# A change to a kernel

A Trainium2 kernel in Tile. Each change is traced through the code before it is run; then its result is given, and at the end why.

## The inputs

From the reference program:

~~~python
D_MODEL = 1024
BATCH = 1
SEQ = 256
DEPTH = 2
CHUNK = 64
HEAD_DIM = 64
N_HEADS = D_MODEL // HEAD_DIM
DECAY_LORA = 64
AAA_LORA = 64
GATE_LORA = 128
GN_EPS = 64e-5
RMS_EPS = 1e-6
Q_BLOCK = 128
D_FF = 3584
N_EXPERTS = 8
TOP_K = 2
MOE_ROW_BLOCK = 256
N_A = (DEPTH + 1) // 2
N_B = DEPTH // 2
kernel_name = 'hybrid_rwkv7_fox_moe_trunk'
_drawn_inputs = setup_inputs
def setup_inputs(seed: int = 0) -> dict:
    key = jax.random.key(seed)
    ks = iter(jax.random.split(key, 40))
    f32 = jnp.float32
    D, H, N, F, E = D_MODEL, N_HEADS, HEAD_DIM, D_FF, N_EXPERTS
    nrm = lambda shape, s: jax.random.normal(next(ks), shape, f32) * s
    uni = lambda shape, lo, hi: jax.random.uniform(next(ks), shape, f32, lo, hi)
    return {
        'x': nrm((BATCH, SEQ, D), 1.0),
        'norm_g': 1.0 + nrm((DEPTH, 2, D), 0.02),
        'final_g': 1.0 + nrm((D,), 0.02),
        'rwkv_mu': uni((N_A, 6, D), 0.0, 1.0),
        'rwkv_w_rkv': nrm((N_A, 3, D, D), D ** -0.5),
        'rwkv_w0': uni((N_A, D), -5.0, 1.0),
        'rwkv_w1': nrm((N_A, D, DECAY_LORA), D ** -0.5),
        'rwkv_w2': nrm((N_A, DECAY_LORA, D), 0.5 * DECAY_LORA ** -0.5),
        'rwkv_a0': nrm((N_A, D), 0.1),
        'rwkv_a1': nrm((N_A, D, AAA_LORA), D ** -0.5),
        'rwkv_a2': nrm((N_A, AAA_LORA, D), 0.5 * AAA_LORA ** -0.5),
        'rwkv_g1': nrm((N_A, D, GATE_LORA), D ** -0.5),
        'rwkv_g2': nrm((N_A, GATE_LORA, D), GATE_LORA ** -0.5),
        'rwkv_k_k': 0.85 + nrm((N_A, D), 0.02),
        'rwkv_k_a': 1.0 + nrm((N_A, D), 0.02),
        'rwkv_r_k': nrm((N_A, H, N), 0.1),
        'rwkv_gn_g': 1.0 + nrm((N_A, D), 0.02),
        'rwkv_gn_b': nrm((N_A, D), 0.02),
        'rwkv_w_o': nrm((N_A, D, D), D ** -0.5),
        'fox_w_in': nrm((N_B, D, 4 * D + H), D ** -0.5),
        'fox_b_f': uni((N_B, H), 1.0, 4.0),
        'fox_q_gain': 1.0 + nrm((N_B, N), 0.02),
        'fox_k_gain': 1.0 + nrm((N_B, N), 0.02),
        'fox_w_o': nrm((N_B, D, D), D ** -0.5),
        'ffn_w_gu': nrm((N_A, D, 2 * F), D ** -0.5),
        'ffn_w_down': nrm((N_A, F, D), F ** -0.5),
        'moe_w_router': nrm((N_B, D, E), D ** -0.5),
        'moe_w_gu': nrm((N_B, E, D, 2 * F), D ** -0.5),
        'moe_w_down': nrm((N_B, E, F, D), F ** -0.5),
    }
def setup_inputs(seed=0):
    import zlib
    import numpy as np
    out = dict(_drawn_inputs(seed))
    spreads = {}
    factors = {'final_g': 2.779,
     'rwkv_k_k': 3.128,
     'rwkv_gn_b': 3.929,
     'fox_q_gain': 8.0,
     'fox_k_gain': 4.17}
    for name, (base, spread) in spreads.items():
        noise = np.random.default_rng([zlib.crc32(name.encode()), seed]).standard_normal(out[name].shape)
        drawn = base * np.exp(spread * noise) if base else spread * noise
        out[name] = __import__('jax').numpy.asarray(drawn.astype(out[name].dtype))
    for name, factor in factors.items():
        out[name] = (out[name] * factor).astype(out[name].dtype)
    return out
~~~

## The kernel

This version passes the check below. Parts that the changes do not touch are left out, as marked.

~~~python
import math
from contextlib import ExitStack
import numpy as np
import concourse.bass as bass
import concourse.tile as tile
from concourse import mybir
from concourse._compat import with_exitstack
F32 = mybir.dt.float32
F32R = mybir.dt.float32r
I32 = mybir.dt.int32
AF = mybir.ActivationFunctionType
ALU = mybir.AluOpType
# ... lines 13 to 15 left out
D = 1024
# ... lines 17 to 20 left out
E = 8
KB = D // 128
# ... lines 23 to 38 left out
    after={'v': 'r'},
# ... lines 40 to 56 left out
for _n, _w in (("ident", 128), ("tri_in", 128), ("tri_ex", 128), ("gmask", 128), ("cind", 2), ("odd16", 1),
# ... lines 58 to 64 left out
def make_consts():
# ... lines 66 to 71 left out
    same = (p // 64) == (j // 64)
    put("ident", p == j)
# ... lines 74 to 91 left out
def tile_trunk(ctx: ExitStack, tc: tile.TileContext, x, norm_g, final_g, mu, w_rkv, w0, w1, w2, a0, a1, a2,
               g1, g2, k_k, k_a, r_k, gn_g, gn_b, w_o, f_w_in, f_bf, f_qg, f_kg, f_wo, ff_gu, ff_dn,
               m_wr, m_gu, m_dn, cst, out, stages=("rwkv", "ffn", "fox", "moe", "fin")):
    nc = tc.nc
    cpool = ctx.enter_context(tc.tile_pool(name="cpool", bufs=1))
    spool = ctx.enter_context(tc.tile_pool(name="spool", bufs=2))
    psum = ctx.enter_context(tc.tile_pool(name="psum", bufs=8, space=PSUM))
    dpool = ctx.enter_context(tc.tile_pool(name="dpool", bufs=1, space=DRAM))
    def ps(name="ps"):
        return psum.tile([128, 512], F32, name=name, tag="ps")
    res = [cpool.tile([128, D], F32, name=f"res{t}") for t in range(2)]
    nc.sync.dma_start(res[0], x[0, 0:128, :])
# ... lines 104 to 108 left out
    def cc(n, lo=0, hi=None, parts=slice(0, 128)):
        a, b = _C[n]
        for rng, t in ctile.items():
            if rng[0] <= a and b <= rng[1]:
                return t[parts, a - rng[0] + lo:(b if hi is None else a + hi) - rng[0]]
        raise KeyError(n)
    nc.sync.dma_start(res[1], x[0, 128:256, :])
    load_consts(cpool, C_RWKV)
    ident = cc("ident")
# ... lines 118 to 121 left out
    NV = 12
    vstack = ExitStack()
    vstack.enter_context(tc.using_default_side("right"))
    vrow = vstack.enter_context(tc.tile_pool(name="vrowp", bufs=1)).tile([NV, D], F32, name="vrow")
# ... lines 126 to 129 left out
    vt = cpool.tile([128, KB, NV], F32, name="vt")
    pv = ps("pv")
    for k in range(KB):
        nc.tensor.transpose(pv[:, k * NV:(k + 1) * NV], vrow[:, k * 128:(k + 1) * 128], ident[:NV, :NV])
    nc.vector.tensor_copy(vt, pv[:, :KB * NV].rearrange("p (k v) -> p k v", v=NV))
    vstack.close()
    def vcol(row, k):
        return vt[:, k, row:row + 1]
    kpn = lambda w: w.rearrange("(k p) n -> p k n", p=128)
    class Weights:
# ... lines 140 to 144 left out
        def load(self):
            while self.free and self.nd < len(self.specs):
# ... lines 147 to 150 left out
                self.raw.append((t, pool))
# ... lines 152 to 161 left out
        def split_next(self):
# ... lines 163 to 165 left out
            self.out.append(hl)
            self.nsp += 1
            if pool is not self.once:
                self.free.append(pool)
# ... lines 170 to 175 left out
            return self.out.pop(0)
    def split(src, hi, lo):
        nc.scalar.copy(hi, src)
        nc.vector.tensor_tensor(lo, src, hi.bitcast(F32), ALU.subtract)
    def mm3(o, lh, ll, rh, rl, first, last):
        nc.tensor.matmul(o, lh, rh, start=first, stop=False)
        nc.tensor.matmul(o, lh, rl, start=False, stop=False)
        nc.tensor.matmul(o, ll, rh, start=False, stop=last)
    def mm3s(o, wh, wl, xh, xl, first, last):
        nc.tensor.matmul(o, wh, xh, start=first, stop=False)
        nc.tensor.matmul(o, wh, xl, start=False, stop=False)
        nc.tensor.matmul(o, wl, xh, start=False, stop=last)
    def rms_stats(t):
        ss = spool.tile([128, 2], F32, name="ss", tag="ss", bufs=4)
        for i in range(2):
            nc.scalar.activation(ps("junk"), res[t][:, i * 512:(i + 1) * 512], AF.Square, accum_out=ss[:, i:i + 1])
        rs = spool.tile([128, 1], F32, name="rs", tag="rs", bufs=4)
        nc.vector.tensor_scalar(rs, ss[:, 1:2], 1.0 / D, RMS_EPS, ALU.mult, ALU.add)
        nc.scalar.activation(rs, ss[:, 0:1], AF.Sqrt, bias=rs, scale=1.0 / D)
        nc.vector.reciprocal(rs, rs)
        return rs
    def rms_T(uT, grow, t):
        n = KB // len(uT)
        rs = rms_stats(t)
        for hf in range(2):
            xn = spool.tile([128, 512], F32, name="xn", tag="xn")
            nc.scalar.activation(xn, res[t][:, hf * 512:(hf + 1) * 512], AF.Copy, scale=rs)
            p = ps("ptr")
            for j in range(4):
                nc.tensor.transpose(p[:, j * 128:(j + 1) * 128], xn[:, j * 128:(j + 1) * 128], ident)
            for i in range(4 // n):
                k = hf * 4 + i * n
                nc.vector.tensor_tensor(
                    uT[k // n][:, :, t * 128:(t + 1) * 128],
                    p[:, i * n * 128:(i + 1) * n * 128].rearrange("p (j t) -> p j t", t=128),
                    vt[:, k:k + n, grow:grow + 1].to_broadcast([128, n, 128]), ALU.mult)
    class Norm:
        def __init__(self, grow, u32, uh=None, ul=None):
            self.grow, self.u32, self.uh, self.ul = grow, u32, uh, ul
            self.rs, self.ss, self.late = [None] * 2, {}, []
        def stat(self, t, hf):
            if hf == 0 and t not in self.ss:
                self.ss[t] = spool.tile([128, 2], F32, name="ss", tag="ss", bufs=4)
            nc.scalar.activation(ps("junk"), res[t][:, hf * 512:(hf + 1) * 512], AF.Square,
                                 accum_out=self.ss[t][:, hf:hf + 1])
        def scale(self, t):
            if self.rs[t] is None:
                self.rs[t] = spool.tile([128, 1], F32, name="rs", tag="rs", bufs=4)
            rs, ss = self.rs[t], self.ss[t]
            nc.vector.tensor_scalar(rs, ss[:, 1:2], 1.0 / D, RMS_EPS, ALU.mult, ALU.add)
            nc.scalar.activation(rs, ss[:, 0:1], AF.Sqrt, bias=rs, scale=1.0 / D)
            nc.vector.reciprocal(rs, rs)
        def rows(self, t, hf):
            ts = slice(t * 128, (t + 1) * 128)
            p = ps("ptr")
            for j in range(4):
                k = hf * 4 + j
                nc.tensor.transpose(p[:, j * 128:(j + 1) * 128], res[t][:, k * 128:(k + 1) * 128], ident)
            u = self.u32[hf][:, :, ts]
            nc.vector.tensor_tensor(u, p.rearrange("p (j t) -> p j t", t=128),
                                    vt[:, hf * 4:hf * 4 + 4, self.grow:self.grow + 1].to_broadcast([128, 4, 128]),
                                    ALU.mult)
            if self.uh is not None:
                split(u, self.uh[hf][:, :, ts], self.ul[hf][:, :, ts])
        def added(self, t, hf):
            self.flush()
            self.late.append((t, hf))
        def flush(self):
            for t, hf in self.late:
                with tc.high_priority(offset=AHEAD):
                    self.rows(t, hf)
                    self.stat(t, hf)
                    if hf == 1:
                        self.scale(t)
            self.late = []
        def all(self):
            for t in range(2):
                for hf in range(2):
                    self.added(t, hf)
            self.flush()
        def across(self, pool):
            p = ps("prs")
            for t in range(2):
                nc.tensor.matmul(p[:, t * 128:(t + 1) * 128], self.rs[t].to_broadcast([128, 128]), ident,
                                 start=True, stop=True)
            rsb = pool.tile([128, T], F32, name="rsb")
            nc.vector.tensor_copy(rsb, p[:, 0:T])
            return rsb
# ... lines 264 to 266 left out
    def add_res(t, nh, p):
        cs = slice(nh * 512, (nh + 1) * 512)
        with tc.high_priority(offset=AHEAD):
            nc.vector.tensor_tensor(res[t][:, cs], res[t][:, cs], p, ALU.add)
    def out_proj_part(pw, W, k0, a, lhs, norm=None):
        ws = [W.get() for _ in range(2)]
        for t in range(2):
            for nh in range(2):
# ... lines 275 to 277 left out
                if k0 + a == KB:
                    add_res(t, nh, pw[t][nh])
                    norm.added(t, nh)
# ... lines 281 to 287 left out
    def ffn_specs():
        sp = []
        for c in range(7):
            for gu in range(2):
                for kh in range(2):
                    n0 = gu * F + c * 512
                    sp.append((kpn(ff_gu[0])[:, kh * 4:kh * 4 + 4, n0:n0 + 512], (4, 512)))
        return sp + [(dn_view(ff_dn[0])[c], (2, D)) for c in range(14)]
    def fox_specs():
# ... lines 297 to 299 left out
        for c in range(4):
            n0 = 3 * D + c * 256
            sp.append((kpn(f_w_in[0])[:, :, n0:n0 + 256], (8, 256)))
        return sp + op_specs(f_wo[0], 4)
    CH = [(0, 1024), (1024, 1024), (2048, 1024), (3072, 512)]
    def expert_specs(wg, wd):
        sp = []
        for n0, w in CH:
            a = 2048 // w
            for gu in range(2):
                for i in range(KB // a):
                    sp.append((kpn(wg)[:, i * a:(i + 1) * a, gu * F + n0:gu * F + n0 + w], (a, w)))
        dn = dn_view(wd)
        return sp + [(dn[c], (2, D)) for c in range(14)]
    def rwkv():
        es = ExitStack()
        qpool = es.enter_context(tc.tile_pool(name="rq", bufs=8))
        xpool = es.enter_context(tc.tile_pool(name="rx", bufs=2))
        mpool = es.enter_context(tc.tile_pool(name="rm", bufs=2))
        wsp = es.enter_context(tc.tile_pool(name="rws", bufs=OPT["sb"]))
        upool = es.enter_context(tc.tile_pool(name="ru", bufs=OPT["nu"]))
        lpool = es.enter_context(tc.tile_pool(name="rl", bufs=2))
        wraw = es.enter_context(tc.tile_pool(name="rwr", bufs=4))
        U2 = lambda shape, name, dt=F32: upool.tile(shape, dt, name=name, tag="u")
        h3 = lambda a: a.rearrange("p (h d) -> p h d", d=HD)
        half = lambda c: slice(64 * (c % 2), 64 * (c % 2) + 64)
# ... lines 326 to 332 left out
        def free(n, kind):
            stock[kind].extend([now[0]] * n)
# ... lines 335 to 338 left out
        def weave(parts):
# ... lines 340 to 353 left out
            while live:
                best = None
                for it in list(live):
                    while it[3] is not None and it[3][0] in "WBUQ":
# ... lines 358 to 370 left out
                    if it[3] is None:
# ... lines 372 to 381 left out
                    if best is None or t < best[0] - OPT["slack"]:
                        best = t, it
                if best is None:
                    assert it[3] is None, ["no part can go on", {k: len(v) for k, v in stock.items()},
# ... lines 386 to 395 left out
                else:
                    end = t + (pe_cost(t, cost, 1.0 if weight is None else weight) if eng == "P" else cost)
# ... lines 398 to 408 left out
        hw = lpool.tile([65, T], F32, name="hw", bufs=1)
        ha = lpool.tile([65, T], F32, name="ha", bufs=1)
        hg = lpool.tile([128, T], F32, name="hg", bufs=1)
        nc.gpsimd.memset(hw[64:65, :], 1.0)
        nc.gpsimd.memset(ha[64:65, :], 1.0)
        def lora_w(parts, name):
            w = qpool.tile([128, KB, 128], F32, name=name, tag="Q")
            wm = qpool.tile([128, KB, 128], F32, name=name + "m", tag="Q")
            for src, n, c0, m in parts:
                nc.scalar.dma_start(w[:, :, c0:c0 + m], kpn(src))
                nc.vector.tensor_tensor(wm[:, :, c0:c0 + m], w[:, :, c0:c0 + m],
                                        vt[:, :, 4 + n:5 + n].to_broadcast([128, KB, m]), ALU.mult)
# ... lines 421 to 432 left out
        def lora_wa():
            yield "B", 1
            p = []
            yield from lora1(lwa, p.append)
# ... lines 437 to 443 left out
        def lora_g():
# ... lines 445 to 447 left out
            yield from lora1(lg, p.append)
# ... lines 449 to 512 left out
        def weights():
            ns = []
            for i, key in enumerate(wkey):
# ... lines 516 to 522 left out
                ns.append(i)
# ... lines 524 to 532 left out
        def mm(o, x, w, first, last):
            if w[1] is None:
# ... lines 535 to 539 left out
        def project():
            for n, (key, nh) in enumerate(OPT["proj"]):
                yield "B", 2
                pp = [ps("pp") for _ in range(2)]
                for i in range(4):
                    yield "W", ("w", n * 4 + i), ("x", key, i)
                    x = xs[key, i]
                    for t in range(2):
                        yield "P", 1.72 if x[1] is None else 1.3
                        for j in range(2):
                            sl = (slice(None), j, slice(t * 128, t * 128 + 128))
                            mm(pp[t], [None if a is None else a[sl] for a in x],
                               [None if a is None else a[:, j, :] for a in wts[n * 4 + i]],
# ... lines 553 to 556 left out
                    if last(2, "x", key, i) and (key != "k" or i % 2 == 1):
                        free(1 if x[1] is None else 2, "Q" if key == "k" else "U")
# ... lines 559 to 580 left out
        def bonus(nh, t):
# ... lines 582 to 584 left out
            nc.gpsimd.tensor_tensor(h3(v), h3(v), bsum[nh, t][:, :, None].to_broadcast([128, 8, HD]), ALU.mult)
# ... lines 586 to 591 left out
        def decay_w(nh):
# ... lines 593 to 595 left out
            cs = slice(nh * 512, (nh + 1) * 512)
            w2s, a2s = U2([65, 512], "w2s"), U2([65, 512], "a2s")
            yield "D", (0.4, 0.05, 0.4, 0.05, 0.73, 0.73, 0.73)
            nc.scalar.dma_start(w2s[0:64, :], w2[0][:, cs])
            nc.scalar.dma_start(w2s[64:65, :], w0[:, cs])
            nc.scalar.dma_start(a2s[0:64, :], a2[0][:, cs])
            nc.scalar.dma_start(a2s[64:65, :], a0[:, cs])
# ... lines 603 to 606 left out
            Mab[nh] = mpool.tile([64, 4, 8, 64], F32, name="Mab")
            nhc[nh] = w2s, a2s, kkb, kab, rkb
            mark("dw", nh)
        def operands(nh, t):
# ... lines 611 to 613 left out
            ts = slice(t * 128, (t + 1) * 128)
# ... lines 615 to 649 left out
            nc.scalar.activation(sq, kk, AF.Square)
# ... lines 651 to 664 left out
            nc.vector.tensor_tensor(h3(kk), h3(kk), rn[:, :, None].to_broadcast([128, 8, HD]), ALU.mult)
# ... lines 666 to 696 left out
            bsum[nh, t] = lpool.tile([128, 8], F32, name="bs", tag=f"bs{nh}{t}", bufs=1)
# ... lines 698 to 700 left out
        def transposed(nh, t, src, o):
# ... lines 702 to 704 left out
            for j in range(4):
                js = slice(j * 128, (j + 1) * 128)
                nc.tensor.transpose(pa[:, js], src[:, js], ident)
# ... lines 708 to 713 left out
        def bkt(nh, t):
            yield "W", ("BK", nh, t)
            for c in (2 * t, 2 * t + 1):
# ... lines 717 to 719 left out
                for j in range(4):
                    js = slice(j * 128, (j + 1) * 128)
                    nc.tensor.transpose(pb[:, js], BK[nh, c][:, js], ident)
# ... lines 723 to 729 left out
        def grams(nh, t):
            for c in (2 * t, 2 * t + 1):
# ... lines 732 to 734 left out
                for par in range(2):
# ... lines 736 to 743 left out
                    h4 = slice(par * 4, par * 4 + 4)
                    for r0, t0, t1, dst in ((0, 0, 64, Mab[nh][:, c, h4, :]), (0, 64, 128, Mrb[nh, c][:, h4, :]),
                                            (64, 0, 128, q[64:128, :, c % 2, :])):
                        yield "V", cost_v(4 * (t1 - t0))
                        mk = cc("gmask", t0, t1, parts=slice(r0, r0 + 64))
                        nc.vector.tensor_tensor(dst, pg3[r0:r0 + 64, :, t0:t1],
                                                mk[:, None, :].to_broadcast([64, 4, t1 - t0]), ALU.mult)
# ... lines 751 to 753 left out
        def solve(nh):
# ... lines 755 to 757 left out
            rows = lambda b: slice(32 * b, 32 * b + 32)
# ... lines 759 to 767 left out
            pr = [slice(0, 64), slice(64, 128)]
# ... lines 769 to 774 left out
            for s in range(1, 31):
                n, w = (s + 1) // 2, 31 - s
                yield "V", 0.25 + 2 * n * w / 960
                tm = lpool.tile([128, 128], F32, name="tm", tag="tm", bufs=2)
                tm = tm[:, 0:n * w].rearrange("p (a b) -> p a b", b=w)
                nc.vector.tensor_tensor(tm, W[:, 0:n, s:s + 1].to_broadcast([128, n, w]),
                                        U[:, s:s + 1, s + 1:32].to_broadcast([128, n, w]), ALU.mult)
# ... lines 782 to 797 left out
            for hf in range(2):
                hq = slice(16 * hf, 16 * hf + 16)
# ... lines 800 to 808 left out
                for j in range(16):
                    nc.tensor.matmul(pB[0:32, j * 32:(j + 1) * 32], m2[rows(0), 16 * hf + j, rows(1)], x11[:, j, :],
# ... lines 811 to 814 left out
                for j in range(16):
                    nc.tensor.matmul(pW[0:32, j * 32:(j + 1) * 32], bsb[:, j, :], w22[:, 16 * hf + j, :],
# ... lines 817 to 821 left out
                for c in (2 * hf, 2 * hf + 1):
                    mark("solve", nh, c)
        def chain(nh, par):
            g3 = lambda a: h3(a)[:, par:8:2, :]
            yield "W", ("v", nh)
            for c in range(4):
# ... lines 828 to 837 left out
                PCb = PC[nh][:, par:8:2, c:c + 1].to_broadcast([64, 4, 64])
# ... lines 839 to 844 left out
                if c < 3:
                    yield "G", cost_g(256), "i"
                    sp = lpool.tile([64, 4, 64], F32, name="sp", tag="sp", bufs=3)
                    nc.gpsimd.tensor_tensor(sp, g3(v)[0:64], PCb, ALU.mult)
                yield "A", cost_a(256)
                rh = lpool.tile([64, 256], F32, name="rh", tag="rh", bufs=3)
# ... lines 851 to 858 left out
                if c < 3:
# ... lines 860 to 866 left out
                    tmp = lpool.tile([64, 4, 64], F32, name="st", tag="st", bufs=2)
# ... lines 868 to 880 left out
        def gates(nh):
# ... lines 882 to 902 left out
        def finish(nh, t):
            yield "W", ("chain", nh, 0, 2 * t + 1), ("chain", nh, 1, 2 * t + 1), ("gate", nh), ("bonus", nh, t)
            y = yt[nh, t]
            yield "U", 4
            st = lpool.tile([128, 16], F32, name="gst", tag="gst", bufs=3)
            mean, rstd = st[:, 0:8], st[:, 8:16]
            yield "V", 2 * cost_v(512) + 0.07
            nc.vector.tensor_reduce(mean, h3(y), AX.X, ALU.add)
            nc.vector.tensor_scalar(mean, mean, 1.0 / HD, None, ALU.mult)
            nc.vector.tensor_tensor(h3(y), h3(y), mean[:, :, None].to_broadcast([128, 8, HD]), ALU.subtract)
            yield "A", cost_a(512)
            sq = U2([128, 512], "ysq")
            nc.scalar.activation(sq, y, AF.Square)
            yield "V", cost_v(512), "i"
            nc.vector.tensor_tensor(y, y, gnb[nh], ALU.mult)
            yield "V", cost_v(512)
            nc.vector.tensor_reduce(rstd, h3(sq), AX.X, ALU.add)
            yield "A", 0.2, "q"
            nc.scalar.activation(rstd, rstd, AF.Sqrt, bias=epsr[:, 0:1], scale=1.0 / HD)
            yield "V", 0.07 + 2 * cost_v(512)
            nc.vector.reciprocal(rstd, rstd)
            nc.vector.tensor_tensor(h3(y), h3(y), rstd[:, :, None].to_broadcast([128, 8, HD]), ALU.mult)
            nc.vector.tensor_tensor(y, y, vsb[nh, t], ALU.add)
            yield "B", 1
            yield "P", 0.44
            p = ps("pz")
            ts = slice(t * 128, (t + 1) * 128)
            for j in range(4):
                nc.tensor.transpose(p[:, j * 128:(j + 1) * 128], y[:, j * 128:(j + 1) * 128], ident)
            yield "V", 0.85
            z = U2([128, 4, 128], "z")
            for j in range(4):
                nc.vector.scalar_tensor_tensor(z[:, j, :], p[:, j * 128:(j + 1) * 128], vcol(10, nh * 4 + j),
                                               gT[nh, j // 2][:, j % 2, ts], ALU.add, ALU.mult)
            free(1, "B")
            zh[nh, t] = U2([128, 4, 128], f"zh{nh}{t}", F32R)
            zl[nh, t] = U2([128, 4, 128], f"zl{nh}{t}", F32R)
            yield "A", cost_a(512)
            nc.scalar.copy(zh[nh, t], z)
            yield "V", cost_v(512)
            nc.vector.tensor_tensor(zl[nh, t], z, zh[nh, t].bitcast(F32), ALU.subtract)
            free(6 if last(2, "fin", nh) else 4, "U")
            mark("fin", nh, t)
        def outp():
            pw = None
            n = len(wkey) - 8
            for i in range(0, 8, 2):
                if i % 4 == 0:
                    yield "W", ("fin", i // 4, 0), ("fin", i // 4, 1)
                if pw is None:
# ... lines 953 to 972 left out
        parts = dict(c00=chain(0, 0), c01=chain(0, 1), c10=chain(1, 0), c11=chain(1, 1), s0=solve(0), s1=solve(1),
                     d=diff(), h=lora_wa(), hg=lora_g(), xk=mixed("k", 1), xr=mixed("r", 0), xv=mixed("v", 2),
                     w=weights(), L=loads(), F=project(), ev=evacuate(), O=outp(),
                     g0=gates(0), g1=gates(1), D0=decay_w(0), D1=decay_w(1))
        for nh in range(2):
            for t in range(2):
                parts.update({f"o{nh}{t}": operands(nh, t), f"b{nh}{t}": bkt(nh, t), f"m{nh}{t}": grams(nh, t),
                              f"f{nh}{t}": finish(nh, t), f"v{nh}{t}": bonus(nh, t)})
# ... lines 981 to 984 left out
    def ffn(W, npool, next_norm):
        es = ExitStack()
        pool = es.enter_context(tc.tile_pool(name="ff", bufs=1, reuse_waits="tile"))
        W.split_ahead()
        norm = Norm(1, *norm_tiles(npool))
        norm.all()
        uh, ul = norm.uh, norm.ul
        rot = es.enter_context(tc.tile_pool(name="ffr", bufs=2, reuse_waits="tile"))
# ... lines 993 to 995 left out
        for c in range(7):
            pgu = [[ps("pgu") for _ in range(2)] for _ in range(2)]
            for gu in range(2):
                ws = [W.get() for _ in range(2)]
                for t in range(2):
                    ts = slice(t * 128, (t + 1) * 128)
# ... lines 1002 to 1009 left out
            for t in range(2):
                sg = spool.tile([128, 512], F32, name="sg", tag="xn")
                nc.scalar.activation(sg, pgu[0][t], AF.Silu, scale=norm.rs[t])
                hm = rot.tile([128, 512], F32, name="hm")
                nc.vector.scalar_tensor_tensor(hm, pgu[1][t], norm.rs[t], sg, ALU.mult, ALU.mult)
                def transposes(c=c, t=t, hm=hm):
                    p = ps("pht")
                    for j in range(4):
                        nc.tensor.transpose(p[:, j * 128:(j + 1) * 128], hm[:, j * 128:(j + 1) * 128], ident)
                    ts = slice(t * 128, (t + 1) * 128)
                    split(p.rearrange("p (j t) -> p j t", j=4), hh[c][:, :, ts], hl[c][:, :, ts])
                late.append(transposes)
        acc = [[ps("acc") for _ in range(2)] for _ in range(2)]
        norm2 = next_norm()
        for cs_ in [[c] for c in range(12)] + [[12, 13]]:
            ws = {c: W.get() for c in cs_}
            for t in range(2):
                ts = slice(t * 128, (t + 1) * 128)
                for nh in range(2):
                    ns = slice(nh * 512, (nh + 1) * 512)
# ... lines 1030 to 1043 left out
    def fox(W, npool, norm, norm2):
        es = ExitStack()
        pool = es.enter_context(tc.tile_pool(name="fx", bufs=1, reuse_waits="tile"))
        rot = es.enter_context(tc.tile_pool(name="fxr", bufs=2, reuse_waits="tile"))
# ... lines 1048 to 1052 left out
        gains = pool.tile([64, 2], F32, name="gains")
        nc.gpsimd.dma_start(gains[:, 0:1], f_qg.rearrange("o d -> d o"))
        nc.gpsimd.dma_start(gains[:, 1:2], f_kg.rearrange("o d -> d o"))
        nc.gpsimd.tensor_scalar(gains[:, 0:1], gains[:, 0:1], HD ** -0.5, None, ALU.mult)
        u32, uh, ul = norm.u32, norm.uh, norm.ul
        rs = norm.rs
# ... lines 1059 to 1062 left out
        def forget():
            for t in range(2):
# ... lines 1065 to 1070 left out
                nc.vector.scalar_tensor_tensor(z, p[:, 0:H], rs[t], bfb, ALU.mult, ALU.add)
# ... lines 1072 to 1086 left out
        def tokmajor(sink):
            pp = [ps("pp") for _ in range(2)]
            ws = [W.get() for _ in range(2)]
            for t in range(2):
                ts = slice(t * 128, (t + 1) * 128)
# ... lines 1092 to 1096 left out
        def qk_norm(t, pp):
            sq = ps("sq")
            nc.scalar.activation(sq, pp, AF.Square, scale=rs[t])
# ... lines 1100 to 1103 left out
            nc.vector.tensor_scalar(rq, rq, rs[t], None, ALU.mult)
            qn = rot.tile([128, 512], F32, name="qn", tag="qn", bufs=4)
            nc.vector.tensor_tensor(h3(qn), h3(pp), rq[:, :, None].to_broadcast([128, 8, HD]), ALU.mult)
            return qn
        def qk_T(dst, gi, nh, qns):
            for t in range(2):
                p = ps("pqt")
                for j in range(4):
                    nc.tensor.transpose(p[:, j * 128:(j + 1) * 128], qns[t][:, j * 128:(j + 1) * 128], ident)
                for par in range(2):
                    h0 = nh * 8 + par
                    nc.scalar.activation(dst[0:64, h0:h0 + 7:2, t * 128:(t + 1) * 128],
                                         p[par * 64:par * 64 + 64, :].rearrange("p (h t) -> p h t", t=128), AF.Copy,
                                         scale=gains[:, gi:gi + 1])
# ... lines 1118 to 1121 left out
        def og():
            wh, wl = W.get()
            p = ps("pog")
            for fb in range(2):
                fs = slice(fb * 128, (fb + 1) * 128)
# ... lines 1127 to 1130 left out
            nc.vector.tensor_tensor(s, p.rearrange("p (a t) -> p a t", a=2),
                                    rsb[:, None, :].to_broadcast([128, 2, T]), ALU.mult)
            nc.scalar.activation(s, s, AF.Tanh, scale=0.5)
            ogs.append(s)
        S, ST, PO = {}, {}, {}
        def scores(h):
# ... lines 1137 to 1139 left out
            s = S[h] = rot.tile([128, 384], F32, name="s", tag="qn", bufs=4)
            m = rot.tile([128, 4], F32, name="m", tag="m", bufs=4)
            for i, (a, b) in enumerate(((0, 128), (128, 384))):
                mk = cc("amask", 128, 256) if i == 0 else cc("amask")
                nc.vector.tensor_tensor_reduce(out=s[:, a:b], in0=pS[:, a:b], in1=mk, scale=1.0, scalar=-3e38,
                                               op0=ALU.add, op1=ALU.max, accum_out=m[:, i:i + 1])
            nc.vector.tensor_scalar(m[:, 0:2], m[:, 0:2], -1.0, None, ALU.mult)
            for i, (a, b) in enumerate(((0, 128), (128, 384))):
                nc.scalar.activation(s[:, a:b], s[:, a:b], AF.Exp, bias=m[:, i:i + 1], accum_out=m[:, 2 + i:3 + i])
# ... lines 1149 to 1151 left out
        def probT(h):
            s = S.pop(h)
            pT = ps("pT")
            for j in range(3):
                nc.tensor.transpose(pT[:, j * 128:(j + 1) * 128], s[:, j * 128:(j + 1) * 128], ident)
            ST[h] = rot.tile([128, 384], F32, name="sT", tag="sT", bufs=3)
            nc.scalar.copy(ST[h], pT[:, 0:384])
        def values(h):
# ... lines 1160 to 1163 left out
            hs, r = slice(h * 64, (h + 1) * 64), slice(hx * 64, hx * 64 + 64)
            nc.tensor.matmul(po[r, 0:T], vtm[0][:, hs], sT[:, 0:256], start=True, stop=False)
            nc.tensor.matmul(po[r, 128:T], vtm[1][:, hs], sT[:, 256:384], start=False, stop=True)
            if hx == 1:
                of = rot.tile([128, T], F32, name="of")
                nc.vector.scalar_tensor_tensor(of, ogs[pair // 2][:, pair % 2, :], 1.0, po[:, 0:T], ALU.add, ALU.mult)
                if pair % 4 == 0:
                    oh[pair // 4] = npool.tile([128, 4, T], F32R, name=f"oh{pair // 4}", tag=f"u32{pair // 4}")
                split(of, oh[pair // 4][:, pair % 4, :], ol[pair // 4][:, pair % 4, :])
        pend = None
        for gi, dst in ((1, kT), (0, qT)):
            for nh in range(2):
                qns = tokmajor(qk_norm)
                if pend is None:
                    forget()
                else:
                    if gi == 1:
                        cumul()
                        rsb = norm.across(pool)
                    qk_T(*pend)
                pend = (dst, gi, nh, qns)
        for nh in range(2):
            tokmajor(lambda t, pp: nc.scalar.activation(vtm[t][:, nh * 512:(nh + 1) * 512], pp, AF.Copy, scale=rs[t]))
            if nh == 0:
                qk_T(*pend)
        pw = None
        for step in range(H + 3):
            if step < H:
                scores(step)
            if step % 2 == 0 and step < 8:
                og()
            if 2 <= step < H + 2:
                probT(step - 2)
            if 3 <= step:
                values(step - 3)
            if step == 12:
                norm2.u32 = [npool.tile([128, 4, T], F32, name=f"mu32{i}", tag=f"ul{i}") for i in range(2)]
                pw = [[ps("pwo") for _ in range(2)] for _ in range(2)]
                out_proj_part(pw, W, 0, 4, lambda k, t: (oh[0][:, k % 4, t * 128:(t + 1) * 128],
                                                         ol[0][:, k % 4, t * 128:(t + 1) * 128]))
        out_proj_part(pw, W, 4, 4, lambda k, t: (oh[1][:, k % 4, t * 128:(t + 1) * 128],
# ... lines 1205 to 1211 stand in the diff
        W.more(hpool, 3, once=True)
        W.more(mob, NRB)
        pool = es.enter_context(tc.tile_pool(name="mo", bufs=1, reuse_waits="tile"))
        gate = pool.tile([128, 2, E], F32, name="gate")
        pos = pool.tile([128, 2, E], F32, name="pos")
        rot = es.enter_context(tc.tile_pool(name="mor", bufs=2, reuse_waits="tile"))
        small = lambda shape, name: pool.tile(shape, F32, name=name)
        prep = ExitStack()
        prep.enter_context(tc.high_priority(offset=AHEAD))
        lg, rk = small([128, 2, E], "lg"), small([128, 2, E], "rk")
        m1, m2, sel, tm = (small([128, 2, E], n) for n in ("m1", "m2", "sel", "tmE"))
        vv = small([128, 4, 2], "vv")
        B4 = [128, E, E]
        for t in range(2):
            p = ps("plg")
            for k in range(KB):
                nc.tensor.matmul(p[:, 0:E], norm.u32[k // 4][:, k % 4, t * 128:(t + 1) * 128], wr[:, k, :],
                                 start=(k == 0), stop=(k == KB - 1))
            nc.vector.tensor_scalar(lg[:, t, :], p[:, 0:E], norm.rs[t], None, ALU.mult)
            other = lg[:, t, None, :].to_broadcast(B4)
            mine = lg[:, t, :, None].to_broadcast(B4)
            gt, eq = (spool.tile([128, 512], F32, name=n, tag="xn")[:, 0:E * E].rearrange("p (a b) -> p a b", a=E)
                      for n in ("gt", "eq"))
            nc.vector.tensor_tensor(eq, other, mine, ALU.is_equal)
            nc.vector.tensor_tensor(eq, eq, cc("tie").rearrange("p (a b) -> p a b", a=E), ALU.mult)
            nc.vector.tensor_tensor(gt, other, mine, ALU.is_gt)
            nc.vector.tensor_tensor(gt, gt, eq, ALU.add)
            nc.vector.tensor_reduce(rk[:, t, :], gt, AX.X, ALU.add)
            nc.vector.tensor_scalar(sel[:, t, :], rk[:, t, :], 1.5, None, ALU.is_lt)
        p = ps("pp0")
        nc.tensor.matmul(p[:, 0:E], cc("tri_strict"), sel[:, 0, :], start=True, stop=True)
        nc.tensor.matmul(p[:, E:2 * E], cc("ones"), sel[:, 0, :], start=True, stop=False)
        nc.tensor.matmul(p[:, E:2 * E], cc("tri_strict"), sel[:, 1, :], start=False, stop=True)
        nc.vector.scalar_tensor_tensor(pos, p[:, 0:2 * E].rearrange("p (t e) -> p t e", e=E), 1.0, sel,
                                       ALU.add, ALU.mult)
        nc.vector.tensor_scalar(pos, pos, 1.0, None, ALU.subtract)
        uh, ul = ([npool.tile([128, D], F32R, name=f"m{n}{t}", tag=f"{n}{t}") for t in range(2)] for n in ("uh", "ul"))
        for hf in range(2):
            cs = slice(hf * 512, (hf + 1) * 512)
            p = ps("pgb")
            for j in range(4):
                nc.tensor.matmul(p[:, j * 128:(j + 1) * 128],
                                 vt[:, hf * 4 + j, 3:4].to_broadcast([128, 128]), ident, start=True, stop=True)
            for t in range(2):
                u = spool.tile([128, 512], F32, name="mu_", tag="xn")
                nc.vector.scalar_tensor_tensor(u, res[t][:, cs], norm.rs[t], p, ALU.mult, ALU.mult)
                split(u, uh[t][:, cs], ul[t][:, cs])
        def gates():
# ... lines 1260 to 1270 left out
            nc.vector.tensor_tensor(gate, m1, vv[:, 3, :, None].to_broadcast([128, 2, E]), ALU.mult)
            nc.vector.tensor_tensor(tm, m2, vv[:, 2, :, None].to_broadcast([128, 2, E]), ALU.mult)
            nc.vector.tensor_tensor(gate, gate, tm, ALU.add)
        p = ps("pcn")
        for t in range(2):
            nc.tensor.matmul(p[:, 0:E], cc("ones"), sel[:, t, :], start=(t == 0), stop=(t == 1))
        cnti = pool.tile([1, E], I32, name="cnti")
        nc.vector.tensor_copy(cnti, p[0:1, 0:E])
        short = small([128, E], "short")
        nc.vector.tensor_scalar(short, p[:, 0:E], 64.5, None, ALU.is_lt)
        fold = pool.tile([128, 128], F32R, name="fold")
        nc.vector.tensor_copy(fold[:, 0:127:2], ident[:, 1:128:2])
        nc.vector.tensor_scalar(fold[:, 1:128:2], ident[:, 1:128:2], 0.0, None, ALU.mult)
        evens = ident.rearrange("p (s a) -> p a s", a=2)
        slots = pool.tile([128, 2, 128], F32, name="slots")
        prep.close()
        def gather(pcols, shorts):
            n = len(pcols)
            ohs = npool.tile([128, 2, 2, 2, 128], F32R, name="ohs", tag="u320")
# ... lines 1290 to 1295 left out
            g = rot.tile([128, KB, 2, 128, 2], F32R, name="xg", bufs=1)
# ... lines 1297 to 1307 left out
            for i in range(n):
                for t in range(2):
                    nc.tensor.transpose(po[:, (i * 2 + t) * 128:(i * 2 + t + 1) * 128], ohs[:, 1, t, i, :].bitcast(F32),
                                        ident)
# ... lines 1312 to 1316 left out
        def pair(W, many, blocks, lhs, out, arms, todo):
            ws = [W.get() for _ in range(2)]
            def passes(short):
# ... lines 1320 to 1327 left out
                for f in arms:
                    f(short)
            if many is None:
                passes(False)
            else:
                with tc.If(many > 64) as arm:
                    passes(False)
                with arm.Else():
                    passes(True)
            for f in todo:
                f()
        def folded(p, b):
            gc = npool.tile([128, 512], F32R, name="gc", tag=f"u32{b}")
            nc.scalar.copy(gc, p)
            return lambda short: short and mm(p, fold, gc, last=True)
        def up_chunk(c, W, g, i, many, todo, arms):
            n0, w = CH[c]
            nb, a = w // 512, 2048 // w
            todo, arms = list(todo), list(arms)
            pgu, sgs, pht = [], [], []
            def first_half():
                for b in range(nb):
                    sg = spool.tile([128, 512], F32, name="sg", tag="xn")
                    nc.scalar.activation(sg, pgu[0][b], AF.Silu)
                    sgs.append(sg)
# ... lines 1353 to 1355 left out
            def transposes(is_short):
                pht[:] = pht or [ps("pht") for _ in range(nb)]
                for b in range(nb):
                    for j in range(4):
# ... lines 1360 to 1362 left out
                        else:
                            nc.tensor.transpose(o, x, ident)
# ... lines 1365 to 1368 left out
            for gu in range(2):
                p = [ps("pgu") for _ in range(nb)]
                pgu.append(p)
                for q in range(KB // a // 2):
                    blocks = [(ti, j, (q * 2 + ti) * a + j) for ti in range(2) for j in range(a)]
                    pair(W, many, blocks, lambda k: g[:, k, i], p, arms.pop(0) if arms else [],
                         ([first_half] if gu == 1 and q == 0 else []) + (todo.pop(0) if todo else []))
                arms = [[folded(x, b) for b, x in enumerate(p)] + (arms.pop(0) if arms else [])]
            return [[second_half], [parts]], [arms[0], [transposes]]
        def down(W, many, todo, arms):
            acc = [ps("acc") for _ in range(2)]
            todo, arms = list(todo), list(arms)
            for q in range(7):
                blocks = [(ti, j, (q * 2 + ti) * 2 + j) for ti in range(2) for j in range(2)]
                pair(W, many, blocks, lambda f: hidden(f // 4)[:, f % 4], acc, arms.pop(0) if arms else [],
                     todo.pop(0) if todo else [])
            return acc
        def scatter(acc, ohT, i, gcol):
            y = [npool.tile([128, 2, 512], F32R, name="y", tag=f"u32{nh}") for nh in range(2)]
            for nh in range(2):
                split(acc[nh], y[nh][:, 0], y[nh][:, 1])
            for t in range(2):
                for nh in range(2):
                    cs = slice(nh * 512, (nh + 1) * 512)
                    p = ps("psc")
                    nc.tensor.matmul(p, ohT[:, i, t, :], y[nh][:, 0], start=True, stop=False)
                    nc.tensor.matmul(p, ohT[:, i, t, :], y[nh][:, 1], start=False, stop=True)
                    nc.vector.scalar_tensor_tensor(res[t][:, cs], p, gcol(t), res[t][:, cs], ALU.mult, ALU.add)
        hx = []
        def hidden(c):
            while len(hx) <= c:
                t = (hpool if hx else pool).tile([128, 2, 4, 128, 2], F32R, name="hx", tag="raw" if hx else "hx")
                hx.extend((t[:, 0], t[:, 1]))
            return hx[c]
        def most():
            mx = pool.tile([128, 1], F32, name="mx")
            nc.vector.tensor_reduce(mx, pos.rearrange("p t e -> p (t e)"), AX.X, ALU.max)
            p = ps("pmx")
            nc.tensor.transpose(p[0:1, 0:128], mx, ident)
            mi = pool.tile([1, 1], F32, name="mi")
            nc.vector.tensor_reduce(mi, p[0:1, 0:128], AX.X, ALU.max)
            mii = pool.tile([1, 1], I32, name="mii")
            nc.vector.tensor_copy(mii, mi)
            return nc.values_load(mii, min_val=0, max_val=T - 1)
        ec = pool.tile([128, 1], F32, name="ec")
        nc.gpsimd.memset(ec, 0.0)
# ... lines 1415 to 1421 stand in the diff
                todo, arms = up_chunk(c, W, g[1], e % 2, many, todo, arms)
# ... lines 1423 to 1428 stand in the diff
            if e == 0:
                top = most()
        for fs in todo:
# ... lines 1432 to 1439 stand in the diff
                pg = rot.tile([128, 2, 2], F32, name="pg")
                for t in range(2):
                    nc.vector.tensor_scalar(pick[:, t, :], cc("iota", 0, E), ec, None, ALU.is_equal)
                for i, src in ((0, pos), (1, gate)):
                    nc.vector.tensor_tensor(prod, pick, src, ALU.mult)
                    nc.vector.tensor_reduce(pg[:, i, :], prod, AX.X, ALU.add)
                nc.vector.tensor_scalar(ec, ec, 1.0, None, ALU.add)
                nc.vector.tensor_scalar(pg[:, 0, :], pg[:, 0, :], 128.0, None, ALU.subtract)
                g = gather([lambda t: pg[:, 0, t:t + 1]], [cc("iota", 0, 1)])
                dyn = lambda w: w[0, bass.ds(e, 1)].rearrange("o d n -> (o d) n")
                W2 = Weights([wraw] * NRA + [mob] * NRB, W.sp, expert_specs(dyn(m_gu), dyn(m_dn)), 2)
                todo, arms = [], []
# ... lines 1452 to 1458 stand in the diff
            rwkv()
    wes = ExitStack()
    tpool = lambda name, bufs: tc.tile_pool(name=name, bufs=bufs, reuse_waits="tile")
    fpool = wes.enter_context(tpool("fn", 1))
    wraw = wes.enter_context(tpool("wraw", NRA))
    specs = []
    if "ffn" in stages:
        specs += ffn_specs()
    if "fox" in stages:
        specs += fox_specs()
    if "moe" in stages:
        for e in range(E):
            specs += expert_specs(m_gu[0, e], m_dn[0, e])
    wsp = [wes.enter_context(tpool("wsph", NWH)), wes.enter_context(tpool("wspl", NWL))]
    W = Weights([wraw] * NRA, wsp, specs, 2)
    W.load()
    mpool = wes.enter_context(tpool("mn", 1))
    wr = mpool.tile([128, KB, E], F32, name="wr")
# ... lines 1477 to 1488 stand in the diff
        norm_fox = ffn(W, fpool, next_norm)
    else:
        norm_fox = next_norm()
        norm_fox.all()
    if "fox" in stages:
        fox(W, fpool, norm_fox, norm_moe)
    else:
# ... lines 1496 to 1522 stand in the diff
        'moe_w_router', 'moe_w_gu', 'moe_w_down']
_OUTS = [((1, 256, 1024), 'float32')]
def kernel(**inputs):
    import numpy as _np
    import concourse.bacc as _bacc
    import concourse.tile as _tile
    from concourse import mybir as _mybir
    from concourse.bass_utils import run_bass_kernel_spmd as _run
    nc = _bacc.Bacc("TRN2", target_bir_lowering=False, num_devices=1)
    arrays, args = {}, []
    for name in _INS + ['consts']:
        a = make_consts() if name == 'consts' else _np.ascontiguousarray(inputs[name])
        arrays[f"in_{name}_dram"] = a
        args.append(nc.dram_tensor(f"in_{name}_dram", a.shape, _mybir.dt.from_np(a.dtype), kind="ExternalInput").ap())
    for i, (shape, dtype) in enumerate(_OUTS):
        dt = _mybir.dt.from_np(_np.dtype(dtype))
        args.append(nc.dram_tensor(f"out_{i}_dram", shape, dt, kind="ExternalOutput").ap())
    with _tile.TileContext(nc) as tc:
        tile_trunk(tc, *args)
    r = _run(nc, [arrays], core_ids=[0])
    return r.results[0]["out_0_dram"]
~~~

## The check

Each version is built for the chip and then run in the instruction-level simulator with its race detector on. The run must end, and the outputs must be finite and agree with the reference within bounds. A version can fail by a data race, a semaphore race, a deadlock, NaN or inf, wrong values, a read of memory that it has not written, or a refusal by the build. The simulator fills memory that was never written with NaN and refuses most reads of bytes that still belong to an earlier tile. Tile gives a tile its slot at its first write; tiles of one tag take their slots in the order in which the code first writes them, while other ready work may be reordered; a deadlock over slots is found when the kernel is built.

## Change 1, to the kernel above

~~~diff
--- before.py
+++ after.py
@@ -1205,7 +1205,7 @@
                                                  ol[1][:, k % 4, t * 128:(t + 1) * 128]), norm2)
         norm2.flush()
         es.close()
-    def moe(W, npool, mpool, norm, last_stats):
+    def moe(W, npool, mpool, norm, last_gains, finish):
         es = ExitStack()
         mob = es.enter_context(tc.tile_pool(name="mob", bufs=NRB, reuse_waits="tile"))
         hpool = es.enter_context(tc.tile_pool(name="mhp", bufs=3, reuse_waits="tile"))
@@ -1415,7 +1415,7 @@
         pcol = lambda e: lambda t: pos[:, t, e:e + 1]
         with tc.high_priority(offset=AHEAD):
             g = gather([pcol(0), pcol(1)], [short[:, 0:1], short[:, 1:2]])
-        todo, arms = [[gates]], []
+        todo, arms, gains = [[gates]], [], []
         for e in range(E):
             many = nc.values_load(cnti[0:1, e:e + 1], engines=(mybir.EngineType.PE,), min_val=0, max_val=T)
             for c in range(len(CH)):
@@ -1423,6 +1423,8 @@
             nxt = {}
             if e % 2 == 1 and e + 1 < E:
                 todo.append([lambda: nxt.update(g=gather([pcol(e + 1), pcol(e + 2)], [short[:, e + 1:e + 2], short[:, e + 2:e + 3]]))])
+            if e == E - 1:
+                todo += [[], [lambda: gains.extend(last_gains())]]
             acc = down(W, many, todo, arms)
             todo, arms = [[lambda acc=acc, o=g[0], e=e: scatter(acc, o, e % 2, lambda t: gate[:, t, e:e + 1])]], []
             g = nxt.get("g", g)
@@ -1432,8 +1434,9 @@
             for f in fs:
                 f()
         nc.scalar.activation(small([128, 1], "pre"), acc[1][:, 0:1], AF.Sqrt, bias=epsq, scale=0.0)
-        last_stats()
-        with tc.If(top > 127):
+        with tc.If(top < 128) as arm:
+            finish(gains)
+        with arm.Else():
             with tc.For_i(0, E, 1) as e:
                 pick = rot.tile([128, 2, E], F32, name="pick")
                 prod = rot.tile([128, 2, E], F32, name="prod")
@@ -1452,7 +1455,7 @@
                 for c in range(len(CH)):
                     todo, arms = up_chunk(c, W2, g[1], 0, None, todo, arms)
                 scatter(down(W2, None, todo, arms), g[0], 0, lambda t: pg[:, 1, t:t + 1])
-            last_stats()
+            finish(last_gains())
         es.close()
     if "rwkv" in stages:
         with tc.manual_schedule():
@@ -1477,12 +1480,28 @@
     load_consts(mpool, C_MOE)
     nc.gpsimd.dma_start(wr, kpn(m_wr[0]))
     fin = Norm(None, None)
-    def last_stats():
+    def last_gains():
+        ps_ = []
         if "fin" in stages:
-            for t in range(2):
+            for hf in range(2):
+                p = ps("pfg")
+                for j in range(4):
+                    nc.tensor.matmul(p[:, j * 128:(j + 1) * 128],
+                                     vt[:, hf * 4 + j, 11:12].to_broadcast([128, 128]), ident, start=True, stop=True)
+                ps_.append(p)
+        return ps_
+    def finish(gains):
+        for t in range(2):
+            if "fin" in stages:
                 for hf in range(2):
                     fin.stat(t, hf)
                 fin.scale(t)
+            for hf in range(2):
+                cs = slice(hf * 512, (hf + 1) * 512)
+                o = res[t][:, cs]
+                if "fin" in stages:
+                    nc.vector.scalar_tensor_tensor(o, o, fin.rs[t], gains[hf], ALU.mult, ALU.mult)
+                nc.sync.dma_start(out[0, t * 128:(t + 1) * 128, cs], o)
     norm_moe = Norm(3, None)
     next_norm = lambda: Norm(2, *norm_tiles(fpool))
     if "ffn" in stages:
@@ -1496,27 +1515,10 @@
         norm_moe.u32 = [fpool.tile([128, 4, T], F32, name=f"mu32{i}", tag=f"ul{i}") for i in range(2)]
         norm_moe.all()
     if "moe" in stages:
-        moe(W, fpool, mpool, norm_moe, last_stats)
+        moe(W, fpool, mpool, norm_moe, last_gains, finish)
     if "moe" not in stages:
-        last_stats()
+        finish(last_gains())
     wes.close()
-    if "fin" in stages:
-        gains = []
-        for hf in range(2):
-            p = ps("pfg")
-            for j in range(4):
-                nc.tensor.matmul(p[:, j * 128:(j + 1) * 128],
-                                 vt[:, hf * 4 + j, 11:12].to_broadcast([128, 128]), ident, start=True, stop=True)
-            gains.append(p)
-    opool = ctx.enter_context(tc.tile_pool(name="out", bufs=4))
-    for t in range(2):
-        for hf in range(2):
-            cs = slice(hf * 512, (hf + 1) * 512)
-            o = res[t][:, cs]
-            if "fin" in stages:
-                o = opool.tile([128, 512], F32, name="o")
-                nc.vector.scalar_tensor_tensor(o, res[t][:, cs], fin.rs[t], gains[hf], ALU.mult, ALU.mult)
-            nc.sync.dma_start(out[0, t * 128:(t + 1) * 128, cs], o)
 _INS = ['x', 'norm_g', 'final_g', 'rwkv_mu', 'rwkv_w_rkv', 'rwkv_w0', 'rwkv_w1', 'rwkv_w2', 'rwkv_a0', 'rwkv_a1',
         'rwkv_a2', 'rwkv_g1', 'rwkv_g2', 'rwkv_k_k', 'rwkv_k_a', 'rwkv_r_k', 'rwkv_gn_g', 'rwkv_gn_b', 'rwkv_w_o',
         'fox_w_in', 'fox_b_f', 'fox_q_gain', 'fox_k_gain', 'fox_w_o', 'ffn_w_gu', 'ffn_w_down',
~~~

### Trace

1. The diff, hunk by hunk.
- Hunk 1: `moe` takes `last_gains, finish` in place of `last_stats`.
- Hunk 2: adds the Python list `gains = []`.
- Hunk 3: at `e == E - 1`, `todo` gains `[]` and a lambda that calls `last_gains()`; two PSUM tiles "pfg" of tag `ps` are written during the last `down`.
- Hunk 4: the unconditional `last_stats()` goes. The condition flips to `top < 128`; the If arm calls `finish(gains)`, and the overflow loop moves to `arm.Else()`.
- Hunk 5: the Else arm ends in `finish(last_gains())`.
- Hunk 6: defines `last_gains` (2 tiles, 8 matmuls from `vt` row 11) and `finish` (stats, in-place scaling of `res`, four DMAs to `out`).
- Hunk 7: new call; the tail block, pool `out` and its four DMAs are removed.

2. Does the lambda run, and once? At e = 7, `e % 2 == 1 and e + 1 < E` is false (8 < 8), so no gather entry is added. `todo` comes from the last `up_chunk` as `[[second_half], [parts]]`, and becomes four entries. `down` loops q = 0..6 and pops one entry per `pair`: q=0 `second_half`, q=1 `parts`, q=2 `[]`, q=3 the lambda, q=4..6 nothing. `down` copies the list, but `gains.extend` mutates the list of `moe`. `gains` holds two tiles before `finish(gains)` is traced, so `gains[0]` and `gains[1]` exist. For e = 0..6 the branch is not taken.

3. Where do the new matmuls stand? In `pair`, `for f in todo: f()` follows the `If`/`Else`, so they lie outside any arm and run on every path. In the traced order they fall between q=3 and q=4 of the open accumulation into `acc[0]`, `acc[1]`. Can `start=True` clear the bits of `acc`? The Trainium skill, PSUM — Partial Sum Buffer, states that such a matmul clears written-bits only in the 2 KiB bank holding its output. `ps()` gives `[128, 512]` fp32, 2048 bytes per partition, one whole bank per tile. `acc` is live, so "pfg" gets other banks. Within a "pfg" bank, j = 0..3 write columns 0:128 to 384:512; each start clears bits, not data, and each matmul overwrites its own columns. All 512 columns end up written.

4. Operands of those matmuls. `vt[:, hf*4+j, 11:12]` has k = 0..7 < KB and row 11 < NV = 12; `vt` lies in `cpool` and is written by `tensor_copy(vt, pv...)` at the start. `ident` is from `load_consts(cpool, C_RWKV)`, also in `cpool`. Both are SBUF fp32, the output is PSUM with 128 columns. The result is out[m, n] = sum over p of vt[p]·ident[p, n] = gain of feature k·128 + n on every partition m, which is what the scaling needs.

5. PSUM slots, 8 for tag `ps`, from q=3 onward. Live at q=3: `acc` (2) and "pfg" (2). The last chunk has w = 512, nb = 1: `pgu` two tiles and "pht" one. `arms` for the last chunk are popped at q=0 and q=1, `second_half` and `parts` run at q=0 and q=1; their bodies are left out. Even with all three still held the count is 7. The `po` tile of the gather at e = 5 feeds `ohT`; those lines are left out as well, and `scatter` uses `ohT` as a matmul operand, so it is an SBUF tile.

6. After `down`: `scatter` takes four "psc" tiles in turn, each freed by its `scalar_tensor_tensor`. With `acc` held until the "pre" activation reads `acc[1][:, 0:1]`: 2 + 2 + 4 = 8, which fits without any wait. The If arm then takes four "junk" tiles, each written once and never read: 2 + at most 4 once the scatter tiles are done. No tile there waits on a release that comes after it.

7. Do the early gains starve the Else arm? They are read only in the If arm. If the builder keeps them until the whole conditional ends, the loop has 6 banks. Peak in `up_chunk` with nb = 2: `pgu[0]` 2, `pgu[1]` 2, "pht" 2 = 6. `first_half` reads `pgu[0]` at gu=1, q=0 into `sg` and so frees it; `folded` copies it earlier still. Across chunks: the previous `pgu[1]` (2) is read by `second_half` at q=0 of the new gu=0 (2), and "pht" (2) follows at q=1: at most 6. In `down`: `acc` 2, `pgu[1]` 1, "pht" 1. `scatter`: `acc` 2 plus rotating "psc". `gather` at loop start holds no long-lived bank beside it in the printed lines; its inner lines are left out. After the loop: 2 old gains + 2 new + rotating "junk". Six banks suffice on every printed stretch.

8. The condition. `top` is an integer in 0..255; `top < 128` is the exact complement of `top > 127`. `pos` is slot index or -1, and top ≥ 128 means an expert with more than 128 tokens. `Else` directly follows its `If`. Exactly one `finish` runs, so the in-place scaling is applied once and `out` is written once.

9. Tiles shared between the arms. `stat` allocates `ss[t]` only `if hf == 0 and t not in self.ss`; `scale` allocates `rs[t]` only `if self.rs[t] is None`. The If arm therefore creates `ss[0]`, `ss[1]`, `rs[0]`, `rs[1]`, and the Else arm reuses the handles. Before, they were created outside the conditional. Is anything read unwritten at run time? In either arm both columns of `ss[t]` are written by `accum_out` (hf = 0, 1) before `tensor_scalar` reads `ss[:, 1:2]`, and `rs` is written by that instruction before the Sqrt reads it. Slots: 2 new tiles per tag with `bufs=4`; `norm_moe.rs` has its last reads in the prep block. How the builder treats a tile first written in one arm and again in its sibling, the Trainium skill does not say; this stays open as a build risk.

10. In-place scaling. For t = 0: two Square activations read `res[0]`, the `rs` chain follows, then `scalar_tensor_tensor(o, o, fin.rs[t], gains[hf], ...)` overwrites each half. It depends on `fin.rs[0]`, which derives from both Squares, so the reads of `res[0]` are complete. t = 1 touches only `res[1]`. Input and output overlap exactly. One PSUM tensor input, one SBUF input, one fp32 pointer scalar at partition 0: legal for VectorE. The DMA source is SBUF, and its read of `o` is a tracked dependency on that write.

11. Removed block. Pool `out` disappears, with its "o" tiles. The four DMAs write rows 0:128 and 128:256, columns 0:512 and 512:1024, disjoint and complete. They now end a conditional arm on `nc.sync`; their semaphores are generated by Tile. `res` is in `cpool`, so `es.close()` and `wes.close()` free nothing they read.

12. Weighing. No printed line gives a race, an unwritten read or a wrong value. The riskiest new access is the read of `gains[hf]` in the If arm, from banks written amid the open `acc` group; `psum.tile([128, 512], F32, ...)` closes it with one bank per tile, and `for f in todo` places the write outside the arms. Remaining risks are a slot deadlock at exactly 6 of 6 banks in the Else loop, then a refusal over `ss`/`rs` shared across arms. Neither follows from the printed code, so a pass is expected.

Verdict before the run: it passes the check (chance of passing: 66 in 100).

### Result

The version deadlocked.

~~~text
DeadlockException: Deadlock detected!
Tile pgx_16042 (needed by I-16012, BassTileLoopBlock from kernel.py::1440) is waiting for a slot of tag 'ps' of pool 'psum' (bufs=8); only 2 of that tag's slots are held (by pfg_15812, pfg_15817), but this control-flow block can't start until as many are free as its body uses.
If the tiles on a line above must be live at the same time, raise bufs= for their tag or give some of them another tag.
  line 1542, in kernel: with _tile.TileContext(nc) as tc:
~~~

## Trying a fix

The message names `pfg_15812` and `pfg_15817` as the two held slots of tag 'ps'. I-16012 is the `For_i` in the `Else` arm; it needs `pgx_16042` and cannot start until as many slots are free as its body uses, so the two held ones leave at most 6 of 8, too few. Step 7 counted simultaneous lifetimes, but the block can't start until as many slots are free as its body uses. The line `todo += [[], [lambda: gains.extend(last_gains())]]` set this off: it writes both PSUM tiles before the `If`, and `finish(gains)` reads them inside it, which keeps them until the conditional is over. The repair must leave no `ps` tile live across the conditional. Copying the gains to SBUF would need 4 KiB per partition held across that loop, and no printed line shows such room. Making them inside the arm that reads them needs no space.

~~~diff
--- before.py
+++ after.py
@@ -1416,5 +1416,5 @@
         with tc.high_priority(offset=AHEAD):
             g = gather([pcol(0), pcol(1)], [short[:, 0:1], short[:, 1:2]])
-        todo, arms, gains = [[gates]], [], []
+        todo, arms = [[gates]], []
         for e in range(E):
             many = nc.values_load(cnti[0:1, e:e + 1], engines=(mybir.EngineType.PE,), min_val=0, max_val=T)
@@ -1424,6 +1424,4 @@
             if e % 2 == 1 and e + 1 < E:
                 todo.append([lambda: nxt.update(g=gather([pcol(e + 1), pcol(e + 2)], [short[:, e + 1:e + 2], short[:, e + 2:e + 3]]))])
-            if e == E - 1:
-                todo += [[], [lambda: gains.extend(last_gains())]]
             acc = down(W, many, todo, arms)
             todo, arms = [[lambda acc=acc, o=g[0], e=e: scatter(acc, o, e % 2, lambda t: gate[:, t, e:e + 1])]], []
@@ -1436,5 +1434,5 @@
         nc.scalar.activation(small([128, 1], "pre"), acc[1][:, 0:1], AF.Sqrt, bias=epsq, scale=0.0)
         with tc.If(top < 128) as arm:
-            finish(gains)
+            finish(last_gains())
         with arm.Else():
             with tc.For_i(0, E, 1) as e:
~~~

Both "pfg" tiles now begin and end in the arm that scales with them, so the loop finds all 8 slots free. The If arm takes 2 gain tiles and 4 "junk" tiles, 6 in all. The remaining risk is `ss` and `rs`, first written in one arm and reused by its sibling; the list `pht` in `transposes` already shares tiles across arms in the passing kernel. A fault hidden behind the deadlock remains possible, but a pass is more likely. Chance of passing: 82 in 100.

The patched version passed the check.

The run confirms that no fault remains for the check once both `last_gains()` calls stand in the arms; the patched version was not run on a chip. It cures the fault. It gives up the early gains, whose matmuls stood inside the last `down`, and keeps the rest of the change. Copying the gains to SBUF before the `If` is untested, and no printed line shows the 4 KiB per partition that it would need. That the read in the arm "keeps them until the conditional is over" is inferred from the message; no printed line states it.

## Why change 1 failed

The deciding rule comes from the message: a control-flow block that does not itself use the held tiles, like this `For_i`, starts only when as many slots of a tag are free as its body uses, up to `bufs`. In the original kernel the gain matmuls came after `moe`, and the last printed read of `acc` came before the `If`, so no printed `ps` tile was held at loop entry.

On a chip. The build stops while the instructions are being ordered, so no program exists and nothing reaches a chip.

The trace in hindsight. Step 7 asked the right question, about the same two tiles and the same loop, and closed it wrongly: "Six banks suffice on every printed stretch." It assumed without checking that for a `tc.For_i` body, as for unrolled code, only the peak of live tiles counts. The printed code showed `bufs=8`, two tiles carried into the conditional, and a body taking at least 27 tiles of tag `ps`: 3 × 6 + 3 in `up_chunk`, 2 `acc` and 4 "psc". The patched version builds the same loop body with `bufs=8`, so those tiles take turns in at most 8 slots. The message does not print how many slots the body asks for, and the `pgx` tile that it names is made in lines left out. Step 12 ranked the 6-of-6 fit as the first remaining risk and still forecast a pass.

The second risk, `ss` and `rs` shared across arms (step 9), is no fault for this check: the patched version calls `finish` on the same `fin` in both arms. The printed `pht` list in `transposes` already shared tiles between arms in the passing kernel.

To carry over. When a change keeps a tile live across a control-flow block, check whether the body of that block uses the same tag. A read in one arm of an `If`/`Else` can hold the tile across a `tc.For_i` in the other arm, as here. Count the free slots at the block's entry against the slots that its body uses, not against the peak of live tiles.
